# A change to a kernel

A Trainium2 kernel in Tile. Each change is traced through the code before it is run; then its result is given, and at the end why.

## The inputs

From the reference program:

~~~python
D_MODEL = 1024
BATCH = 1
SEQ = 1024
DEPTH = 1
POOL_WINDOWS = (2, 4, 8, 16)
POOL_WIDTH = D_MODEL // 2
POOL_GROUP = POOL_WIDTH // len(POOL_WINDOWS)
N_HEADS = 8
QK_NOPE = 64
QK_ROPE = 32
QK_HEAD = QK_NOPE + QK_ROPE
V_HEAD = 64
ATTN_WIDTH = N_HEADS * V_HEAD
Q_LORA = D_MODEL // 4
KV_LORA = D_MODEL // 8
MIX_WIDTH = POOL_WIDTH + ATTN_WIDTH
IN_SPLITS = (POOL_WIDTH, POOL_WIDTH, Q_LORA, KV_LORA, QK_ROPE, ATTN_WIDTH)
IN_WIDTH = sum(IN_SPLITS)
ROPE_THETA = 10000.0
Q_BLOCK = 128
EPS = 1e-6
kernel_name = "hybrid_pool_mla_adaln_encoder_layer"
_drawn_inputs = setup_inputs
def setup_inputs(seed: int = 0) -> dict:
    key = jax.random.key(seed)
    ks = jax.random.split(key, 20)
    L, D = DEPTH, D_MODEL
    nrm = lambda k, shape, fan: jax.random.normal(k, shape, jnp.float32) * fan ** -0.5
    gain = lambda k, shape: 1.0 + 0.05 * jax.random.normal(k, shape, jnp.float32)
    return {
        "x": jax.random.normal(ks[0], (BATCH, SEQ, D), jnp.float32),
        "c": jax.random.normal(ks[1], (BATCH, D), jnp.float32),
        "positions": jnp.tile(jnp.arange(SEQ, dtype=jnp.int32)[None, :], (BATCH, 1)),
        "ada_w": nrm(ks[2], (L, D, 3 * D), D) * 0.5,
        "ada_b": 0.02 * jax.random.normal(ks[3], (L, 3 * D), jnp.float32),
        "norm_g": gain(ks[4], (L, D)),
        "w_in": nrm(ks[5], (L, D, IN_WIDTH), D),
        "pool_w": nrm(ks[6], (L, len(POOL_WINDOWS), POOL_GROUP, POOL_GROUP), POOL_GROUP),
        "pool_scale": gain(ks[7], (L, POOL_WIDTH)),
        "g_q_lat": gain(ks[8], (L, Q_LORA)),
        "w_uq": nrm(ks[9], (L, Q_LORA, N_HEADS * QK_HEAD), Q_LORA),
        "g_kv_lat": gain(ks[10], (L, KV_LORA)),
        "w_ukv": nrm(ks[11], (L, KV_LORA, N_HEADS * (QK_NOPE + V_HEAD)), KV_LORA),
        "g_qnorm": gain(ks[12], (L, QK_HEAD)),
        "g_knorm": gain(ks[13], (L, QK_HEAD)),
        "w_out": nrm(ks[14], (L, MIX_WIDTH, D), MIX_WIDTH),
    }
def setup_inputs(seed=0):
    import zlib
    import numpy as np
    out = dict(_drawn_inputs(seed))
    spreads = {}
    factors = {'ada_b': 5.407,
     'norm_g': 5.913,
     'pool_scale': 8.0,
     'g_q_lat': 8.0,
     'w_uq': 4.902,
     'g_kv_lat': 8.0,
     'g_qnorm': 8.0,
     'g_knorm': 8.0}
    for name, (base, spread) in spreads.items():
        noise = np.random.default_rng([zlib.crc32(name.encode()), seed]).standard_normal(out[name].shape)
        drawn = base * np.exp(spread * noise) if base else spread * noise
        out[name] = __import__('jax').numpy.asarray(drawn.astype(out[name].dtype))
    for name, factor in factors.items():
        out[name] = (out[name] * factor).astype(out[name].dtype)
    return out
~~~

## The kernel

This version passes the check below.

~~~python
from contextlib import ExitStack
import concourse.bass as bass
import concourse.tile as tile
from concourse import mybir
from concourse._compat import with_exitstack
from concourse.masks import make_identity
F32 = mybir.dt.float32
F32R = mybir.dt.float32r
F16 = mybir.dt.float16
I32 = mybir.dt.int32
AF = mybir.ActivationFunctionType
ALU = mybir.AluOpType
AX = mybir.AxisListType
PSUM = bass.MemoryType.PSUM
P = 128
S = 1024
D = 1024
NK = 8
H = 8
LAT = 416
HD = 96
HW = 97
VW = 130
EPS = 1e-6
WINDOWS = (2, 4, 8, 16)
MAGIC = 12582912.0
TWO_PI_PARTS = (6.28125, 0.001934051513671875, 1.255422830581665e-06, 2.430839973754928e-10)
INV_2PI = 0.15915494309189535
GC = 384
XH = 6
XS = (0, 1)
YX = (1, 2)
SMK = 0
SQ = 512
TBK = 4
YS = (8, 9, 10, 11, 12, 13)
NF = 6
LAG = 6
RR = (2,)
RSP = (1, 2, 3, 4)
RSL = (1, 2, 3, 4)
AF0 = (1, 5)
AFL = (2, 6)
ON = (2, 2)
TS = (4, 6)
VH = (4, 5, 6, 7)
GTG = ("xl5", "xh6", "xl6", "xh7")
RT = ("xh4", "xl4", "xh5", "xh1")
LN2 = 0.6931471805599453
SM_AB, SM_NG, SM_GL, SM_PS, SM_INV, SM_EDGE, SM_N = 0, 24, 32, 35, 39, 55, 119
@with_exitstack
def body(ctx, tc, small, cond, xT, ada_sc, ada_sh, ada_gt, w_lat, w_fm, pool_w, w_uq, w_ukv, gains, pos, w_out, out):
    nc = tc.nc
    V, A, G, T, SY = nc.vector, nc.scalar, nc.gpsimd, nc.tensor, nc.sync
    def f32(ap):
        return ap.bitcast(F32)
    cp = ctx.enter_context(tc.tile_pool(name="const", bufs=1))
    wp = ctx.enter_context(tc.tile_pool(name="wring", bufs=2))
    xp = ctx.enter_context(tc.tile_pool(name="xsplit", bufs=1))
    def const(shape, name, dt=F32):
        return cp.tile(shape, dt, tag=name, name=name)
    sm = const([P, SM_N], "small")
    adab_s = sm[:, SM_AB:SM_AB + 24]
    ng_s = sm[:, SM_NG:SM_NG + 8]
    glat_s = sm[:, SM_GL:SM_GL + 3]
    ps_s = sm[:, SM_PS:SM_PS + 4]
    inv_s = sm[:, SM_INV:SM_INV + 16]
    edge_s = sm[:, SM_EDGE:SM_EDGE + 64]
    ident = const([P, P], "ident")
    make_identity(nc, ident)
    identr = const([P, P], "identr", F32R)
    V.tensor_copy(identr, ident)
    ones = const([P, P], "ones")
    V.memset(ones, 1.0)
    ebias = const([P, 1], "ebias")
    V.memset(ebias, 6.0 * LN2)
    ab1 = const([P, NK], "ab1")
    a_col = const([P, NK], "a_col")
    shift = const([P, NK], "shift")
    gate = const([P, NK], "gate")
    rstd = const([P, NK], "rstd")
    rb = const([P, S], "rb")
    bias_fm = const([P, 12], "bias_fm")
    vsc = const([P, 1], "vsc")
    ksc = const([P, 1], "ksc")
    esc = const([P, 1], "esc")
    nesc = const([P, 1], "nesc")
    xh = [xp.tile([P, S], F32R, tag=f"xh{k}", name=f"xh{k}") for k in range(NK)]
    xl = [xp.tile([P, S], F32R, tag=f"xl{k}", name=f"xl{k}") for k in range(NK)]
    def mod_col(dst, w, cb):
        V.scalar_tensor_tensor(w, w, 1.0, cb, ALU.mult, ALU.mult, accum_out=dst)
    def rsqrt0(y, v):
        V.tensor_scalar(y.bitcast(I32), v.bitcast(I32), 1, None, ALU.logical_shift_right)
        V.tensor_scalar(y.bitcast(I32), y.bitcast(I32), -1.0, 1597463007.0, ALU.mult, ALU.add)
    def rsqrt_(tmp, dst, ssq, n, d):
        v, t = tmp[:, 0, :n], tmp[:, 1, :n]
        V.tensor_scalar(v, ssq, 1.0 / d, EPS, ALU.mult, ALU.add)
        rsqrt0(dst, v)
        for _ in range(3):
            V.tensor_tensor(t, dst, dst, ALU.mult)
            V.scalar_tensor_tensor(t, t, -0.5, v, ALU.mult, ALU.mult)
            V.scalar_tensor_tensor(dst, t, 1.5, dst, ALU.add, ALU.mult)
    pre = ctx.enter_context(ExitStack())
    bank = pre.enter_context(tc.tile_pool(name="psB", bufs=7, space=PSUM))
    smallp = pre.enter_context(tc.tile_pool(name="psC", bufs=1, space=PSUM))
    def bk(name):
        return bank.tile([P, 512], F32, tag="b", name=name)
    def sbk(name):
        return smallp.tile([P, 512], F32, tag="sm", name=name)
    fm_ps = {}
    def fm_weights(i):
        raw = wp.tile([P, NK, P], F32, tag="raw", name=f"fraw{i}")
        SY.dma_start(raw, w_fm[i])
        hi = wp.tile([P, NK, P], F32R, tag="whi", name=f"whi{i}")
        lo = wp.tile([P, NK, P], F32R, tag="wlo", name=f"wlo{i}")
        for k in range(NK):
            ak = a_col[:, k:k + 1]
            A.activation(hi[:, k, :], raw[:, k, :], AF.Copy, scale=ak)
            V.scalar_tensor_tensor(lo[:, k, :], raw[:, k, :], ak, f32(hi[:, k, :]), ALU.mult, ALU.subtract)
        return raw, hi, lo
    def fm_bias(i, pb):
        G.tensor_tensor(pb, pb, shift.unsqueeze(2).broadcast_to([P, NK, P]), ALU.mult)
        for n in (4, 2, 1):
            G.tensor_tensor(pb[:, :n], pb[:, :n], pb[:, n:2 * n], ALU.add)
        psb = sbk(f"psb{i}")
        T.matmul(psb[:, 0:1], pb[:, 0, :], ones[:, 0:1], start=True, stop=True)
        V.tensor_copy(bias_fm[:, i:i + 1], psb[:, 0:1])
    def fm_mm(i, hi, lo, k0=0, k1=NK):
        if k0 == 0:
            fm_ps[i] = [bk(f"fps{i}_{n}") for n in range(2)]
        ps = fm_ps[i]
        for k in range(k0, k1):
            for j, (w, x_) in enumerate(((hi, xh), (hi, xl), (lo, xh))):
                for n in range(2):
                    T.matmul(ps[n], w[:, k, :], x_[k][:, n * 512:(n + 1) * 512],
                             start=(k == 0 and j == 0), stop=(k == NK - 1 and j == 2))
        return ps
    fm_w = {}
    def fm_tile(i):
        if i not in fm_w:
            fm_w[i] = fm_weights(i)
        raw, hi, lo = fm_w.pop(i)
        if i + 1 < 12:
            fm_w[i + 1] = fm_weights(i + 1)
        ps = fm_mm(i, hi, lo)
        fm_bias(i, raw)
        return ps
    tab = ctx.enter_context(ExitStack())
    tb = tab.enter_context(tc.tile_pool(name="tab", bufs=1, side="right"))
    TA = tb.tile([P, NK, 32], F32, tag="TA", name="TA")
    TB = tb.tile([P, NK, 32], F32, tag="TB", name="TB")
    krr = tb.tile([P, NK, 32], F32, tag="krr", name="krr")
    rqk = tb.tile([P, 2, NK, H], F32, tag="rqk", name="rqk")
    up = ctx.enter_context(ExitStack())
    mp = up.enter_context(tc.tile_pool(name="mid", bufs=1, side="right"))
    lat = mp.tile([P, NK, LAT], F32, tag="lat", name="lat")
    rlat = mp.tile([P, 2, NK], F32, tag="rlat", name="rlat")
    gn = rb[:, 704:896].rearrange("p (i c) -> p i c", i=2)
    ggk = mp.tile([P, 64], F32, tag="ggk", name="ggk")
    gqr, gkr = gn[:, 0, 64:], gn[:, 1, 64:]
    KA = krr
    KB = mp.tile([P, NK, 32], F32, tag="KB", name="KB")
    pos_i = mp.tile([P, NK], I32, tag="pos_i", name="pos_i")
    posf = mp.tile([P, NK], F32, tag="posf", name="posf")
    wu_tags = ("wuqh", "wuql", "wkvh", "wkvl")
    with ExitStack() as pa:
        ap = pa.enter_context(tc.tile_pool(name="pA", bufs=1))
        cb = ap.tile([P, D], F32, tag="cb", name="cb")
        SY.dma_start(sm, small)
        SY.dma_start(cb, cond)
        A.activation(cb, cb, AF.Silu)
        wlh = [ap.tile([P, LAT], F32R, tag=f"wlh{k}", name=f"wlh{k}") for k in range(NK)]
        wll = [ap.tile([P, LAT], F32R, tag=f"wll{k}", name=f"wll{k}") for k in range(NK)]
        wlr = [ap.tile([P, LAT], F32, tag=f"wlr{k}", name=f"wlr{k}") for k in range(NK)]
        sumsq = ap.tile([P, S], F32, tag="sumsq", name="sumsq")
        a_raw = ap.tile([P, NK], F32, tag="a_raw", name="a_raw")
        sh_raw = ap.tile([P, NK], F32, tag="sh_raw", name="sh_raw")
        NT1 = 7
        lps = [bk(f"lps{t}") for t in range(NT1)]
        def lat_mm(ps, t, k, passes=(0, 1, 2)):
            ts_ = slice(t * P, (t + 1) * P)
            for i in passes:
                l, r = ((xh, wlh), (xh, wll), (xl, wlh))[i]
                T.matmul(ps[:, :LAT], l[k][:, ts_], r[k], start=(k == 0 and i == 0),
                         stop=(k == NK - 1 and i == 2))
        ascs = []
        for k in range(NK):
            pool, tag = (wp, "raw") if k in (0, 1, 6, 7) else (mp, wu_tags[k - 2])
            ascs.append(pool.tile([P, D], F32, tag=tag, name=f"asc{k}"))
        def lat_prep(k):
            xr = ap.tile([P, S], F32, tag="xr", name=f"xr{k}", bufs=3)
            asc = ascs[k]
            SY.dma_start(asc, ada_sc[k])
            if k == 0:
                V.tensor_scalar(ab1, adab_s[:, 8:16], 1.0, None, ALU.add)
            SY.dma_start(xr, xT[k])
            SY.dma_start(wlr[k], w_lat[k])
            mod_col(a_raw[:, k:k + 1], asc, cb)
            V.tensor_scalar(a_col[:, k:k + 1], a_raw[:, k:k + 1], ab1[:, k:k + 1], ng_s[:, k:k + 1],
                            ALU.add, ALU.mult)
            A.activation(xh[k], xr, AF.Copy)
            G.tensor_tensor(xl[k], xr, f32(xh[k]), ALU.subtract)
            A.activation(wlh[k], wlr[k], AF.Copy, scale=a_col[:, k:k + 1])
            V.scalar_tensor_tensor(wll[k], wlr[k], a_col[:, k:k + 1], f32(wlh[k]), ALU.mult, ALU.subtract)
            return xr
        def lat_sq(k, xr):
            if k == 0:
                A.activation(sumsq, xr, AF.Square)
            else:
                sq = ap.tile([P, S], F32, tag="sq", name=f"sq{k}", bufs=2)
                A.activation(sq, xr, AF.Square)
                for eng, c_ in ((V, slice(0, SQ)), (G, slice(SQ, S))):
                    eng.tensor_tensor(sumsq[:, c_], sumsq[:, c_], sq[:, c_], ALU.add)
        def small_loads():
            SY.dma_start(gn, gains)
            SY.dma_start(pos_i, pos)
        def tables():
            V.tensor_tensor(ggk, gn[:, 0, 0:64], gn[:, 1, 0:64], ALU.mult)
            gm = rb[:, 512:704].rearrange("p (i c) -> p i c", i=3)
            p2 = ap.tile([P, 4], F32, tag="p2", name="p2")
            for i, g_ in enumerate((ggk, gqr, gkr)):
                n = g_.shape[1]
                V.scalar_tensor_tensor(gm[:, i, :n], g_, -1.0, g_, ALU.mult, ALU.max)
                V.tensor_reduce(p2[:, i:i + 1], gm[:, i, :n], AX.X, ALU.max)
            V.tensor_scalar(p2[:, 0:3], p2[:, 0:3], 1e-15, 1e15, ALU.max, ALU.min)
            V.tensor_scalar(p2[:, 0:3].bitcast(I32), p2[:, 0:3].bitcast(I32), 0x7F800000, None, ALU.bitwise_and)
            V.tensor_tensor(p2[:, 3:4], p2[:, 1:2], p2[:, 2:3], ALU.mult)
            V.tensor_tensor(p2[:, 3:4], p2[:, 3:4], p2[:, 0:1], ALU.max)
            V.tensor_scalar(esc, p2[:, 3:4], 1.0 / 1024.0, None, ALU.mult)
            V.tensor_scalar(nesc, p2[:, 3:4], -1.0 / 1024.0, None, ALU.mult)
            V.reciprocal(ksc, p2[:, 3:4])
            V.tensor_scalar(ksc, ksc, 8.0, None, ALU.mult)
            V.tensor_scalar(gkr, gkr, p2[:, 1:2], None, ALU.mult)
            V.reciprocal(p2[:, 1:2], p2[:, 1:2])
            V.tensor_scalar(gqr, gqr, p2[:, 1:2], None, ALU.mult)
            ang, kk, sn, cs = (rb[:, j * P:j * P + P].rearrange("p (t c) -> p t c", t=NK) for j in range(4))
            V.tensor_copy(posf, pos_i)
            V.tensor_tensor(ang, posf.unsqueeze(2).broadcast_to([P, NK, 16]),
                            inv_s.unsqueeze(1).broadcast_to([P, NK, 16]), ALU.mult)
            for m in (4096.0, 1.0):
                V.tensor_scalar(kk, ang, INV_2PI / m, MAGIC, ALU.mult, ALU.add)
                V.tensor_scalar(kk, kk, MAGIC, None, ALU.subtract)
                for part in TWO_PI_PARTS:
                    V.scalar_tensor_tensor(ang, kk, -part * m, ang, ALU.mult, ALU.add)
            V.tensor_scalar(ang, ang, 3.1415925, -3.1415925, ALU.min, ALU.max)
            V.scalar_tensor_tensor(kk, ang, -1.0, ang, ALU.mult, ALU.max)
            V.tensor_scalar(kk, kk, -1.0, 1.5707963267948966, ALU.mult, ALU.add)
            A.activation(sn, ang, AF.Sin)
            A.activation(cs, kk, AF.Sin)
            for ta, tb_, g in ((TA, TB, gqr), (KA, KB, gkr)):
                for hf in range(2):
                    c_ = slice(hf * 16, hf * 16 + 16)
                    gb = g[:, c_].unsqueeze(1).broadcast_to([P, NK, 16])
                    V.tensor_tensor(ta[:, :, c_], cs, gb, ALU.mult)
                    V.tensor_tensor(tb_[:, :, c_], sn, gb, ALU.mult)
        xrs = {0: lat_prep(0)}
        for k in range(NK):
            if k + 1 < NK:
                xrs[k + 1] = lat_prep(k + 1)
            for passes in ((0,), (1,), (2,)):
                for t in range(NT1):
                    lat_mm(lps[t], t, k, passes)
            lat_sq(k, xrs[k])
            if k == SMK:
                small_loads()
            if k == TBK:
                tables()
        for t in range(NT1):
            A.activation(lat[:, t, :], lps[t][:, :LAT], AF.Copy)
        fraw0, fhi0, flo0 = fm_weights(0)
        pst = sbk("pst")
        for t in range(NK):
            T.matmul(pst[:, t:t + 1], sumsq[:, t * P:(t + 1) * P], ones[:, 0:1], start=True, stop=True)
        rsqrt_(ap.tile([P, 2, NK], F32, tag="rx", name="rx"), rstd, pst[:, :NK], NK, D)
        lp7 = bk("lps7")
        for k in range(NK):
            lat_mm(lp7, 7, k)
        A.activation(lat[:, 7, :], lp7[:, :LAT], AF.Copy)
        for d in range(NK):
            if d < 4:
                ash = mp.tile([P, D], F32, tag=wu_tags[d], name=f"ash{d}")
            elif d < 7:
                ash = ap.tile([P, D], F32, tag="xr", name=f"ash{d}", bufs=3)
            else:
                ash = ap.tile([P, D], F32, tag="sq", name=f"ash{d}", bufs=2)
            SY.dma_start(ash, ada_sh[d])
            mod_col(sh_raw[:, d:d + 1], ash, cb)
        V.tensor_tensor(shift, sh_raw, adab_s[:, 0:8], ALU.add)
        fm_mm(0, fhi0, flo0, 0, 3)
        fm_mm(0, fhi0, flo0, 3, 5)
        for t in range(NK):
            dg = ap.tile([P, P], F32, tag="dg", name=f"dg{t}", bufs=3)
            V.tensor_scalar(dg, ident, rstd[:, t:t + 1], None, ALU.mult)
            if t % 4 == 0:
                pr = bk(f"pr{t}")
            T.matmul(pr[:, (t % 4) * P:(t % 4 + 1) * P], ones, dg, start=True, stop=True)
            if t % 4 == 3:
                A.activation(rb[:, (t - 3) * P:(t + 1) * P], pr, AF.Copy)
        fm_mm(0, fhi0, flo0, 5, 8)
        fm_w[1] = fm_weights(1)
        lacc = ap.tile([P, LAT], F32, tag="lacc", name="lacc")
        for k in range(NK):
            if k == 0:
                V.tensor_scalar(lacc, wlr[k], shift[:, 0:1], None, ALU.mult)
            else:
                V.scalar_tensor_tensor(lacc, wlr[k], shift[:, k:k + 1], lacc, ALU.mult, ALU.add)
        pbl = sbk("pbl")
        T.matmul(pbl[:, :LAT], ones, lacc, start=True, stop=True)
        lbias = lacc
        A.activation(lbias, pbl[:, :LAT], AF.Copy)
        lssq = const([P, 2, NK], "lssq")
        for t in range(NK):
            V.scalar_tensor_tensor(lat[:, t, :], lat[:, t, :], rstd[:, t:t + 1], lbias, ALU.mult, ALU.add)
            for j, (c0, c1) in enumerate(((0, 256), (256, 384))):
                jk = ap.tile([P, 256], F32, tag="ljk", name=f"ljk{t}{j}", bufs=2)
                A.activation(jk[:, :c1 - c0], lat[:, t, c0:c1], AF.Square, accum_out=lssq[:, j, t:t + 1])
        wuqh = mp.tile([P, 2, 768], F32R, tag="wuqh", name="wuqh")
        wuql = mp.tile([P, 2, 768], F32R, tag="wuql", name="wuql")
        wkvh = mp.tile([P, 1024], F32R, tag="wkvh", name="wkvh")
        wkvl = mp.tile([P, 1024], F32R, tag="wkvl", name="wkvl")
        for k in range(2):
            uqr = ap.tile([P, 768], F32, tag="xr", name=f"uqr{k}", bufs=3)
            SY.dma_start(uqr, w_uq[:, k, :])
            A.activation(wuqh[:, k, :], uqr, AF.Copy, scale=glat_s[:, k:k + 1])
            V.scalar_tensor_tensor(wuql[:, k, :], uqr, glat_s[:, k:k + 1], f32(wuqh[:, k, :]),
                                   ALU.mult, ALU.subtract)
        ukr = ap.tile([P, 1024], F32, tag="xr", name="ukr", bufs=3)
        SY.dma_start(ukr, w_ukv)
        A.activation(wkvh, ukr, AF.Copy, scale=glat_s[:, 2:3])
        V.scalar_tensor_tensor(wkvl, ukr, glat_s[:, 2:3], f32(wkvh), ALU.mult, ALU.subtract)
        rsqrt_(cp.tile([P, 2, NK], F32, tag="rq", name="rq"), rlat[:, 0, :], lssq[:, 0, :], NK, 256)
        rsqrt_(cp.tile([P, 2, NK], F32, tag="rk", name="rk"), rlat[:, 1, :], lssq[:, 1, :], NK, 128)
        sqv = ap.tile([P, 512], F32, tag="sq", name="sqv", bufs=2)
        A.activation(sqv, ukr[:, 512:], AF.Square, scale=glat_s[:, 2:3])
        pv = sbk("pv")
        T.matmul(pv, ones, sqv, start=True, stop=True)
        vmx = const([P, 1], "vmx")
        V.tensor_reduce(vmx, pv, AX.X, ALU.max)
        V.tensor_scalar(vmx, vmx, float(P), 1e-30, ALU.mult, ALU.max)
        vbits = const([P, 1], "vbits")
        rsqrt0(vbits, vmx)
        V.tensor_scalar(vbits.bitcast(I32), vbits.bitcast(I32), 0x7F800000, None, ALU.bitwise_and)
        V.tensor_scalar(vsc, vbits, 4096.0, None, ALU.mult)
        fm_bias(0, fraw0)
    qp = ctx.enter_context(tc.tile_pool(name="qkv", bufs=1, reuse_waits="tile"))
    QT = qp.tile([P, NK, H, HD], F32, tag="QT", name="QT")
    KT = qp.tile([P, NK, H, HD], F32, tag="KT", name="KT")
    VT = qp.tile([P, NK, H, VW], F16, tag="VT", name="VT")
    G.memset(VT[:, :, :, 64:65], 1.0)
    yp = [qp.tile([P, S], F32, tag="yp0", name="yp0")]
    upl = up.enter_context(tc.tile_pool(name="pU", bufs=1, side="right"))
    ssq = upl.tile([P, 2, NK, H], F32, tag="ssq", name="ssq")
    kr2 = upl.tile([P, NK], F32, tag="kr2", name="kr2")
    rkv = upl.tile([P, NK], F32, tag="rkv", name="rkv")
    V.tensor_scalar(rkv, rlat[:, 1, :], vsc, None, ALU.mult)
    def rope_key():
        V.tensor_tensor(KA, lat[:, :, 384:416], KA, ALU.mult)
        V.tensor_tensor(KB, lat[:, :, 384:416], KB, ALU.mult)
        V.tensor_tensor(krr[:, :, 0:16], KA[:, :, 0:16], KB[:, :, 16:32], ALU.subtract)
        V.tensor_tensor(krr[:, :, 16:32], KA[:, :, 16:32], KB[:, :, 0:16], ALU.add)
    def rb_mul(dst, ps):
        for n in range(2):
            V.tensor_tensor(dst[:, n * 512:(n + 1) * 512], ps[n], rb[:, n * 512:(n + 1) * 512], ALU.mult)
    def up_tr(t):
        pt = sbk(f"pt{t}")
        for j in range(3):
            T.transpose(pt[:, j * P:(j + 1) * P], lat[:, t, j * P:(j + 1) * P], ident)
        lth = upl.tile([P, 3, P], F32R, tag="lth", name=f"lth{t}", bufs=2)
        ltl = upl.tile([P, 3, P], F32R, tag="ltl", name=f"ltl{t}", bufs=2)
        p3 = pt[:, :384].rearrange("p (j c) -> p j c", j=3)
        A.activation(lth, p3, AF.Copy)
        V.tensor_tensor(ltl, p3, f32(lth), ALU.subtract)
        return lth, ltl
    def up_tok(t, lth, ltl):
        rq = rlat[:, 0, t:t + 1]
        rk = rlat[:, 1, t:t + 1]
        for n in range(2):
            pq = bk(f"pq{t}{n}")
            i = 0
            for j in range(2):
                for l, r in ((lth, wuqh), (lth, wuql), (ltl, wuqh)):
                    T.matmul(pq[:, :384], l[:, j, :], r[:, j, n * 384:(n + 1) * 384], start=(i == 0), stop=(i == 5))
                    i += 1
            pqv = pq[:, :384].rearrange("p (h d) -> p h d", h=4)
            A.activation(QT[:, t, n * 4:n * 4 + 4, :], pqv, AF.Copy, scale=rq)
            A.activation(pqv, pqv, AF.Square, scale=rq)
            V.tensor_reduce(ssq[:, 0, t, n * 4:n * 4 + 4], pqv, AX.X, ALU.add)
        pkv = []
        for n in range(2):
            pk = bk(f"pk{t}{n}")
            for i, (l, r) in enumerate(((lth, wkvh), (lth, wkvl), (ltl, wkvh))):
                T.matmul(pk, l[:, 2, :], r[:, n * 512:(n + 1) * 512], start=(i == 0), stop=(i == 2))
            pkv.append(pk.rearrange("p (h d) -> p h d", h=H))
        V.scalar_tensor_tensor(KT[:, t, :, 0:64], pkv[0], rk, ggk.unsqueeze(1).broadcast_to([P, H, 64]),
                               ALU.mult, ALU.mult)
        A.activation(pkv[0], pkv[0], AF.Square, scale=rk)
        V.tensor_reduce(ssq[:, 1, t, :], pkv[0], AX.X, ALU.add)
        A.activation(VT[:, t, :, 0:64], pkv[1], AF.Copy, scale=rkv[:, t:t + 1])
        V.scalar_tensor_tensor(VT[:, t, :, 65:129], pkv[1], rkv[:, t:t + 1], VT[:, t, :, 0:64],
                               ALU.mult, ALU.subtract)
        jk = upl.tile([P, 32], F32, tag="jk", name=f"jk{t}", bufs=2)
        A.activation(jk, lat[:, t, 384:416], AF.Square, accum_out=kr2[:, t:t + 1])
    def up_norm():
        V.tensor_tensor(ssq[:, 1], ssq[:, 1], kr2.unsqueeze(2).broadcast_to([P, NK, H]), ALU.add)
        tmp = upl.tile([P, 2, P], F32, tag="lth", name="rh", bufs=2)
        rsqrt_(tmp, rqk.rearrange("p a t h -> p (a t h)"), ssq.rearrange("p a t h -> p (a t h)"), 2 * NK * H, 96)
        V.tensor_scalar(rqk[:, 0], rqk[:, 0], 128.0 * HD ** -0.5, None, ALU.mult)
        V.tensor_scalar(rqk[:, 1], rqk[:, 1], ksc, None, ALU.mult)
    rb_mul(yp[0], fm_ps[0])
    raw, hi, lo = fm_w.pop(1)
    fm_mm(1, hi, lo, 0, 5)
    lt = up_tr(0)
    fm_mm(1, hi, lo, 5, 8)
    fm_bias(1, raw)
    for t in range(NK):
        if t == 2:
            fm_w[2] = fm_weights(2)
        nxt = up_tr(t + 1) if t + 1 < NK else None
        up_tok(t, *lt)
        lt = nxt
    A.activation(yp[0], yp[0], AF.Silu, bias=bias_fm[:, 0:1])
    rope_key()
    up_norm()
    up.close()
    gp = ctx.enter_context(tc.tile_pool(name="gates", bufs=1, reuse_waits="tile"))
    yp += [gp.tile([P, S], F32, tag=f"yp{i}", name=f"yp{i}") for i in range(1, 4)]
    dpx = ctx.enter_context(ExitStack())
    dp = dpx.enter_context(tc.tile_pool(name="pD", bufs=1, side="right", reuse_waits="tile"))
    def pool_sums(gi, ps):
        w = WINDOWS[gi]
        u = dp.tile([P, S + 16], F32, tag="t0", name=f"u{gi}")
        G.memset(u[:, 0:8], 0.0)
        G.memset(u[:, S + 8:], 0.0)
        uc = u[:, 8:S + 8]
        rb_mul(uc, ps)
        A.activation(uc, uc, AF.Identity, bias=bias_fm[:, 2 * gi + 1:2 * gi + 2])
        s_ = gp.tile([P, S + 16], F32, tag="gT0", name=f"s{gi}_0")
        G.tensor_tensor(s_[:, 1:S + 15], u[:, 0:S + 14], u[:, 1:S + 15], ALU.add)
        lo_, m = 1, 1
        for lev in range(gi):
            n_ = gp.tile([P, S + 16], F32, tag=f"gT{1 - lev % 2}", name=f"s{gi}_{lev + 1}")
            l2, h2 = lo_ + m, S + 16 - lo_ - m
            G.tensor_tensor(n_[:, l2:h2], s_[:, l2 - m:h2 - m], s_[:, l2 + m:h2 + m], ALU.add)
            s_, lo_, m = n_, l2, m * 2
        hw = w // 2
        V.tensor_tensor(s_[:, 8:8 + hw], s_[:, 8:8 + hw], edge_s[:, gi * 16:gi * 16 + hw], ALU.mult)
        V.tensor_tensor(s_[:, S + 8 - hw:S + 8], s_[:, S + 8 - hw:S + 8],
                        edge_s[:, gi * 16 + 8:gi * 16 + 8 + hw], ALU.mult)
        sc = s_[:, 8:S + 8]
        V.scalar_tensor_tensor(sc, sc, 1.0 / w, uc, ALU.mult, ALU.subtract)
        dh = gp.tile([P, S], F32R, tag="gT2", name=f"dh{gi}")
        dl = gp.tile([P, S], F32R, tag="gT3", name=f"dl{gi}")
        A.activation(dh, sc, AF.Copy)
        V.tensor_tensor(dl, sc, f32(dh), ALU.subtract)
        return dh, dl
    def pool_map(gi, dh, dl):
        pwr = dp.tile([P, P], F32, tag="pwr", name=f"pwr{gi}")
        SY.dma_start(pwr, pool_w[gi])
        pwh = dp.tile([P, P], F32R, tag="pwh", name=f"pwh{gi}")
        pwl = dp.tile([P, P], F32R, tag="pwl", name=f"pwl{gi}")
        V.tensor_copy(pwh, pwr)
        V.tensor_tensor(pwl, pwr, f32(pwh), ALU.subtract)
        sg = yp[gi]
        for n in range(2):
            c_ = slice(n * 512, (n + 1) * 512)
            pp = bk(f"pps{gi}{n}")
            for j, (w_, d_) in enumerate(((pwh, dh), (pwh, dl), (pwl, dh))):
                T.matmul(pp, w_, d_[:, c_], start=(j == 0), stop=(j == 2))
            V.scalar_tensor_tensor(sg[:, c_], pp, ps_s[:, gi:gi + 1], sg[:, c_], ALU.mult, ALU.mult)
    def up_tail(t):
        V.tensor_tensor(QT[:, t], QT[:, t], rqk[:, 0, t, :].unsqueeze(2).broadcast_to([P, H, HD]), ALU.mult)
        V.tensor_tensor(KT[:, t, :, 0:64], KT[:, t, :, 0:64],
                        rqk[:, 1, t, :].unsqueeze(2).broadcast_to([P, H, 64]), ALU.mult)
        V.tensor_tensor(KT[:, t, :, 64:], krr[:, t, :].unsqueeze(1).broadcast_to([P, H, 32]),
                        rqk[:, 1, t, :].unsqueeze(2).broadcast_to([P, H, 32]), ALU.mult)
        ra = dp.tile([P, H, 32], F32, tag="ra", name=f"ra{t}")
        rbt = dp.tile([P, H, 32], F32, tag="rbt", name=f"rbt{t}")
        V.tensor_tensor(ra, QT[:, t, :, 64:], TA[:, t, :].unsqueeze(1).broadcast_to([P, H, 32]), ALU.mult)
        V.tensor_tensor(rbt, QT[:, t, :, 64:], TB[:, t, :].unsqueeze(1).broadcast_to([P, H, 32]), ALU.mult)
        V.tensor_tensor(QT[:, t, :, 64:80], ra[:, :, 0:16], rbt[:, :, 16:32], ALU.subtract)
        V.tensor_tensor(QT[:, t, :, 80:96], ra[:, :, 16:32], rbt[:, :, 0:16], ALU.add)
    pend = None
    for gi in range(4):
        if gi == 0:
            up_tail(0)
        else:
            rb_mul(yp[gi], fm_tile(2 * gi))
            A.activation(yp[gi], yp[gi], AF.Silu, bias=bias_fm[:, 2 * gi:2 * gi + 1])
        ps = fm_tile(2 * gi + 1) if gi else fm_ps[1]
        if pend is not None:
            pool_map(*pend)
        pend = (gi, *pool_sums(gi, ps))
        if gi:
            up_tail(2 * gi - 1)
            up_tail(2 * gi)
    up_tail(7)
    gT = [None] * 4
    def gate_tile(i, ps):
        gT[i] = gp.tile([P, S], F32, tag=f"gT{i}", name=f"gT{i}")
        rb_mul(gT[i], ps)
        A.activation(gT[i], gT[i], AF.Silu, bias=bias_fm[:, 8 + i:9 + i])
    gate_tile(0, fm_tile(8))
    ps = fm_tile(9)
    pool_map(*pend)
    gate_tile(1, ps)
    dpx.close()
    tab.close()
    dpx = ctx.enter_context(ExitStack())
    dp = dpx.enter_context(tc.tile_pool(name="pD2", bufs=1, side="right", reuse_waits="tile"))
    ep = ctx.enter_context(tc.tile_pool(name="pE", bufs=2, reuse_waits="tile"))
    qs, ks = {}, {}
    srcs = {}
    def src_init(b, tiles):
        srcs[b] = tiles
        for w in range(2):
            V.memset(tiles[w][:, :, :, 0:1], 0.0)
            V.memset(tiles[w][:, :, :, HW:], 0.0)
        V.memset(tiles[1][:, 0, :, 0:1], 1.0)
    def conv_hi(h, w, t0=0, t1=NK):
        V.tensor_copy(srcs[h % 2][w][:, 0, t0:t1, 1:HW], (QT, KT)[w][:, t0:t1, h, :])
    def conv_lo(h, w, eng, t0=0, t1=NK):
        s_ = srcs[h % 2][w]
        eng.tensor_tensor(s_[:, 1, t0:t1, 1:HW], (QT, KT)[w][:, t0:t1, h, :], s_[:, 0, t0:t1, 1:HW], ALU.subtract)
    def turn(h, w):
        if w == 0 and h > 1:
            G.memset(srcs[h % 2][0][:, 0, 0:4, 0:1], 0.0)
        if h == 0:
            d_ = (dp.tile([P, 2, S], F16, tag="t2", name="q0") if w == 0 else
                  dp.tile([P, 2, S], F16, tag="t3", name="k0"))
        else:
            d_ = xp.tile([P, 2, S], F16, tag=f"x{'hl'[w]}{h % 3}", name=f"{'qk'[w]}{h}")
        SY.dma_start_transpose(d_.rearrange("p a (t c) -> p (a t) c", c=P),
                               srcs[h % 2][w].rearrange("p a t c -> p (a t c)"))
        (qs, ks)[w][h] = (d_[:, 0], d_[:, 1])
    mx0 = ep.tile([P, 4, 2], F32, tag="mx", name="mx0")
    def first_max(qt, n):
        ps = bk(f"rs0{qt}{n}")
        T.matmul(ps, qs[0][0][:HW, qt * P:(qt + 1) * P], ks[0][0][:HW, n * 512:(n + 1) * 512],
                 start=True, stop=True)
        V.tensor_reduce(mx0[:, qt, n:n + 1], ps, AX.X, ALU.max)
    def prep_max(h, qt):
        ps = rsp.tile([P, 2, 512], F32, tag="r", name=f"rs{h}{qt}")
        for n in range(2):
            T.matmul(ps[:, n], qs[h][0][:HW, qt * P:(qt + 1) * P], ks[h][0][:HW, n * 512:(n + 1) * 512],
                     start=True, stop=True)
        s_ = srcs[h % 2][0]
        V.tensor_reduce(s_[:, 0, qt, 0:1], ps, AX.XY, ALU.max, negate=True)
        if qt == 3:
            SY.dma_start_transpose(qs[h][0][:, 0:512].rearrange("p (t c) -> p t c", c=P),
                                   s_[:, 0, 0:4, :].rearrange("p t c -> p (t c)"))
    def first_row():
        nm = ep.tile([P, 4], F32R, tag="nm", name="nm0")
        V.tensor_reduce(nm, mx0, AX.X, ALU.max, negate=True)
        ps = bk("row0")
        for i in range(4):
            T.matmul(ps[0:1, i * P:(i + 1) * P], nm[:, i:i + 1], identr, start=True, stop=True)
        A.activation(qs[0][0][0:1, 0:512], ps[0:1, :], AF.Copy)
    src_init(0, [dp.tile([P, 2, NK, P], F16, tag=f"t{w}", name=f"src0{w}") for w in range(2)])
    for w in (1, 0):
        conv_hi(0, w)
        conv_lo(0, w, V)
        turn(0, w)
    gate_tile(2, fm_tile(10))
    raw, hi, lo = fm_w.pop(11)
    for j in range(8):
        ps = fm_mm(11, hi, lo, j, j + 1)
        if 2 <= j < 6:
            first_max(j - 2, 0)
            first_max(j - 2, 1)
        if j == 4:
            src_init(1, [xp.tile([P, 2, NK, P], F16, tag=f"x{a}3", name=f"src1{a}") for a in "hl"])
            for w in (1, 0):
                conv_hi(1, w)
                conv_lo(1, w, G)
                turn(1, w)
        if j == 6:
            first_row()
    fm_bias(11, raw)
    gT[3] = gp.tile([P, S], F32, tag="gT3", name="gT3")
    rb_mul(gT[3], ps)
    pre.close()
    ctx.enter_context(tc.manual_schedule())
    stp = ctx.enter_context(tc.tile_pool(name="psS", bufs=2, space=PSUM, reuse_waits="tile"))
    avp = ctx.enter_context(tc.tile_pool(name="psV", bufs=1, space=PSUM, reuse_waits="tile"))
    rsp = ctx.enter_context(tc.tile_pool(name="psR", bufs=1, space=PSUM, reuse_waits="tile"))
    jobs = [(h, st_ // 4, st_ % 4) for h in range(H) for st_ in range(8)]
    stt, pfs, pas, pts, bps = {}, {}, {}, {}, {}
    rings = {"a": [0, (xp, "xl5"), (xp, "xh6"), (xp, "xl6"), (xp, "xh7"), (wp, "whi")],
             "t": [0, (wp, "wlo"), (wp, "wlo"), (dp, "t2"), (dp, "t3")]}
    def a_tile(r, shape, name):
        ring = rings[r]
        pool, tag = ring[1 + ring[0] % (len(ring) - 1)]
        ring[0] += 1
        return pool.tile(shape, F16, tag=tag, name=name)
    def scores(i, n):
        h, hf, j = jobs[i]
        if n == 0:
            pool, tag = (rsp, "r") if hf and j in RR else (stp, "st")
            stt[i] = pool.tile([P, 2, 512], F32, tag=tag, name=f"st{h}{hf}{j}")
        qh_, ql_ = qs[h]
        kh_, kl_ = ks[h]
        if hf == 0:
            kt = j * 2 + n
            for a, (l, r) in enumerate(((kh_, qh_), (kh_, ql_), (kl_, qh_))):
                T.matmul(stt[i][:, n], l[:HW, kt * P:(kt + 1) * P], r[:HW, 0:512], start=(a == 0), stop=(a == 2))
            return
        qt = 4 + j
        for a, (l, r) in enumerate(((qh_, kh_), (qh_, kl_), (ql_, kh_))):
            T.matmul(stt[i][:, n], l[:HW, qt * P:(qt + 1) * P], r[:HW, n * 512:(n + 1) * 512],
                     start=(a == 0), stop=(a == 2))
        if n:
            bps[i] = ep.tile([P, 1], F32, tag="bp", name=f"bp{h}{j}")
            V.tensor_reduce(bps[i], stt[i], AX.XY, ALU.max)
            V.tensor_scalar(bps[i], bps[i], nesc, 6.0 * LN2, ALU.mult, ALU.add)
    def expo(i):
        h, hf, j = jobs[i]
        pfs[i] = xp.tile([P, 2, 512], F32, tag=("xh4", "xl4", "xh5")[i % 3], name=f"p{h}{hf}{j}")
        A.activation(pfs[i], stt.pop(i), AF.Exp, bias=bps.pop(i) if hf else ebias, scale=esc)
    def p_hi(i):
        h, hf, j = jobs[i]
        pas[i] = a_tile("a", [P, 2, 2, 512], f"ph{h}{hf}{j}")
        c_ = slice(0, GC if i % 8 in VH else 512)
        A.activation(pas[i][:, 0, :, c_], pfs[i][:, :, c_], AF.Copy)
    def p_lo(i, eng, c_):
        eng.tensor_tensor(pas[i][:, 1, :, c_], pfs[i][:, :, c_], pas[i][:, 0, :, c_], ALU.subtract)
    def p_turn(i):
        h, hf, j = jobs[i]
        if hf:
            pts[i] = a_tile("t", [P, 2 * NK, P], f"pt{h}{j}")
            SY.dma_start_transpose(pts[i], pas.pop(i).rearrange("p a n c -> p (a n c)"))
    avt = {}
    opair = {}
    def attend(i, n):
        h, hf, j = jobs[i]
        if j == 0 and n == 0:
            avt[0] = avp.tile([P, 2, 512], F32, tag="av", name=f"av{h}{hf}")
        def acc(qt, kt, hi, lo):
            o_ = avt[0][:, qt // 2, (qt % 2) * 256:(qt % 2) * 256 + 129]
            T.matmul(o_, hi, VT[:, kt, h, 0:129], start=kt == 0 and qt % 2 == 0, stop=False, skip_group_check=True)
            T.matmul(o_[:, 0:65], lo, VT[:, kt, h, 0:65], start=False, stop=kt == NK - 1, skip_group_check=True)
        if hf == 0:
            for qt in range(4):
                c_ = slice(qt * P, (qt + 1) * P)
                acc(qt, j * 2 + n, pas[i][:, 0, n, c_], pas[i][:, 1, n, c_])
            if n:
                pas.pop(i)
        else:
            for kt in range(4 * n, 4 * n + 4):
                acc(j, kt, pts[i][:, kt], pts[i][:, NK + kt])
    ovs = {}
    def out_copy(i):
        h, hf, _ = jobs[i]
        a4 = avt[0].rearrange("p b (i c) -> p (b i) c", i=2)
        ov = ovs[h, hf] = rb[:, hf * 512:hf * 512 + 260].rearrange("p (i c) -> p i c", i=4)
        A.activation(ov, a4[:, :, 64:129], AF.Copy)
        V.tensor_tensor(ov[:, :, 1:], a4[:, :, 0:64], ov[:, :, 1:], ALU.add)
    def out_norm(i):
        h, hf, _ = jobs[i]
        ov = ovs.pop((h, hf))
        rec = ep.tile([P, 4, 1], F32, tag="rec", name=f"rec{h}{hf}")
        V.tensor_scalar(rec, ov[:, :, 0:1], vsc, None, ALU.mult)
        V.reciprocal(rec, rec)
        if h % 2 == 0 and hf == 0:
            opair[0] = xp.tile([P, 2, 4, P], F32, tag="xl7", name=f"op{h}")
        V.tensor_tensor(opair[0][:, hf, :, (h % 2) * 64:(h % 2) * 64 + 64], ov[:, :, 1:],
                        rec.broadcast_to([P, 4, 64]), ALU.mult)
    last = []
    def out_tr(h, hfs, pt):
        for hf in hfs:
            for j in range(4):
                T.transpose(pt[:, hf, j * P:(j + 1) * P], opair[0][:, hf, j, :], ident)
        c_ = slice(hfs[0] * 512, hfs[-1] * 512 + 512)
        pv = pt[:, hfs[0]:hfs[-1] + 1].rearrange("p b c -> p (b c)")
        if h < H - 1:
            V.tensor_tensor(gT[h // 2][:, c_], pv, gT[h // 2][:, c_], ALU.mult)
        else:
            if not last:
                last.append(dp.tile([P, S], F32, tag="t0", name="ylast"))
            V.tensor_copy(last[0][:, c_], pv)
    yh, yl = [None] * NK, [None] * NK
    yq, yk = [], []
    def y_split(k, halves=(0, 1), parts=(0, 1)):
        if not yq:
            yq.append(qp.tile([P, 6, S], F32R, tag="QT", name="yq"))
            yk.append(qp.tile([P, 6, S], F32R, tag="KT", name="yk"))
        if 0 in halves and 0 in parts and k < 6:
            t_, j = (yq, yk)[k // 3][0], 2 * (k % 3)
            yh[k], yl[k] = t_[:, j], t_[:, j + 1]
        elif 0 in halves and 0 in parts:
            pool, th, tl = ((xp, "xh0", "xl0"), (dp, "t1", "t2"))[k - 6]
            yh[k] = pool.tile([P, S], F32R, tag=th, name=f"yh{k}")
            yl[k] = pool.tile([P, S], F32R, tag=tl, name=f"yl{k}")
        y = (yp + gT)[k]
        c_ = slice(halves[0] * 512, halves[-1] * 512 + 512)
        if 0 in parts:
            A.activation(yh[k][:, c_], y[:, c_], AF.Copy)
        if 1 in parts:
            V.tensor_tensor(yl[k][:, c_], y[:, c_], f32(yh[k][:, c_]), ALU.subtract)
    ow = {}
    def out_load(d):
        raw = wp.tile([P, NK, P], F32, tag="raw", name=f"oraw{d}")
        SY.dma_start(raw, w_out[d])
        ow[d] = [raw]
    def out_split(d, halves=(0, 1), parts=(0, 1), eng=V):
        if 0 in halves and 0 in parts:
            for m, tag in enumerate(("whi", "wlo")):
                ow[d].append(xp.tile([P, NK, P], F32R, tag=f"x{'hl'[m]}{d + 2}", name=f"o{tag}{d}") if d < 2 else
                             wp.tile([P, NK, P], F32R, tag=tag, name=f"o{tag}{d}"))
        raw, hi, lo = ow[d]
        c_ = slice(halves[0] * 4, halves[-1] * 4 + 4)
        if 0 in parts:
            A.activation(hi[:, c_], raw[:, c_], AF.Copy)
        if 1 in parts:
            eng.tensor_tensor(lo[:, c_], raw[:, c_], f32(hi[:, c_]), ALU.subtract)
    gc = {}
    def gate_cols(d):
        agt = xp.tile([P, D], F32, tag=GTG[d % 4], name=f"agt{d}")
        SY.dma_start(agt, ada_gt[d])
        gc[d] = agt
    extra = {}
    XE = G
    def at(h, step, f, *a):
        extra.setdefault((h, step), []).append((f, a))
    at(4, 0, out_load, 0)
    at(4, 0, out_load, 1)
    for n in range(2):
        for part in range(2):
            for d in range(2):
                at(XH + d, XS[part] + 4 * n, out_split, d, (n,), (part,), XE)
            at(6 + n, YX[part] + 4 - 4 * n, y_split, 0, (n,), (part,))
    xr, ps = {}, {}
    def res_load(d):
        xr[d] = xp.tile([P, S], F32, tag=RT[d % 4], name=f"xres{d}")
        SY.dma_start(xr[d], xT[d])
    def new(d):
        pool, tag = (stp, "st") if d % 3 else (rsp, "r")
        t_ = pool.tile([P, 2, 512], F32, tag=tag, name=f"ops{d}")
        ps[d] = [t_[:, 0], t_[:, 1]]
    def fill(d, k0, k1, ns=(0, 1)):
        hi, lo = ow[d][1:]
        for k in range(k0, k1):
            for j, (w_, y_) in enumerate(((hi, yh), (hi, yl), (lo, yh))):
                for n in ns:
                    T.matmul(ps[d][n], w_[:, k, :], y_[k][:, n * 512:(n + 1) * 512],
                             start=(k == 0 and j == 0), stop=(k == NK - 1 and j == 2))
    def out_end(d, n):
        c_ = slice(n * 512, n * 512 + 512)
        V.scalar_tensor_tensor(xr[d][:, c_], ps[d][n], gate[:, d:d + 1], xr[d][:, c_], ALU.mult, ALU.add)
        if d == NK - 1:
            SY.dma_start(out[d][:, c_], xr[d][:, c_])
        elif n:
            SY.dma_start(out[d], xr[d])
    at(7, 8, new, 0)
    for k in range(NF):
        at(7, 8 + k, fill, 0, k, k + 1)
    for k in range(1, 7):
        at(7, YS[k - 1], y_split, k)
    for i in range(len(jobs) + LAG + 1):
        live = i < len(jobs)
        h, step = i // 8, i % 8
        a_ = i - LAG
        av_ok = 0 <= a_ < len(jobs)
        rsu = RSP.index(step) if live and h + 1 < H and step in RSP else None
        e_ = i - 1 if 0 <= i - 1 < len(jobs) else None
        if 0 <= i - 3 < len(jobs):
            if (i - 3) % 8 in VH:
                V.tensor_copy(pas[i - 3][:, 0, :, GC:], pfs[i - 3][:, :, GC:])
            p_lo(i - 3, V, slice(GC, 512))
            pfs.pop(i - 3)
            p_turn(i - 3)
        if av_ok and step in AF0:
            attend(a_, 0)
            attend(a_, 1)
            if jobs[a_][2] == 3:
                out_copy(a_)
        if live:
            scores(i, 0)
        if rsu is not None and step not in RSL:
            prep_max(h + 1, rsu)
        if live and h + 2 < H and step < 4:
            c_ = (1 - step // 2, step % 2 * 4, step % 2 * 4 + 4)
            conv_hi(h + 2, *c_)
            conv_lo(h + 2, c_[0], G, *c_[1:])
        if live and h + 2 < H and step in TS:
            turn(h + 2, 1 - TS.index(step))
        for hf in range(2):
            for n_ in (a_ - ON[hf],) if live else range(a_ - ON[hf], a_):
                if 0 <= n_ < len(jobs) and jobs[n_][1:] == (hf, 3) and jobs[n_][:2] in ovs:
                    out_norm(n_)
        if e_ is not None and jobs[e_][1] == 0:
            expo(e_)
        if 0 <= i - 2 < len(jobs):
            p_hi(i - 2)
            p_lo(i - 2, G, slice(0, GC))
        if e_ is not None and jobs[e_][1]:
            expo(e_)
        if av_ok and step not in AF0 + AFL:
            attend(a_, 0)
        if live:
            scores(i, 1)
        if av_ok and step in AFL:
            attend(a_, 0)
        if rsu is not None and step in RSL:
            prep_max(h + 1, rsu)
        if av_ok and step not in AF0:
            attend(a_, 1)
            if jobs[a_][2] == 3:
                out_copy(a_)
        if live and step == 0 and h in (3, 5, 7):
            out_tr(h - 2, (0, 1), rsp.tile([P, 2, 512], F32, tag="r", name=f"yt{h}"))
        if i == 68:
            out_tr(H - 1, (0,), stp.tile([P, 2, 512], F32, tag="st", name="yt8"))
        for f, a in extra.pop((min(h, H - 1), i - 8 * min(h, H - 1)), []):
            f(*a)
    assert not extra
    fill(0, NF, 7)
    out_tr(H - 1, (1,), avp.tile([P, 2, 512], F32, tag="av", name="ytl"))
    A.activation(gT[3], gT[3], AF.Silu, bias=bias_fm[:, 11:12])
    cb2 = dp.tile([P, D], F32, tag="t3", name="cb2")
    SY.dma_start(cb2, cond)
    A.activation(cb2, cb2, AF.Silu)
    V.tensor_tensor(gT[3], last[0], gT[3], ALU.mult)
    y_split(7)
    for d in range(2):
        res_load(d)
    out_load(2)
    for d in range(4):
        gate_cols(d)
    new(1)
    fill(1, 0, 4)
    fill(0, 7, 8)
    for d in range(NK):
        mod_col(gate[:, d:d + 1], gc.pop(d), cb2)
        if d + 4 < NK:
            gate_cols(d + 4)
        if d == 3:
            out_split(2)
    V.tensor_tensor(gate, gate, adab_s[:, 16:24], ALU.add)
    fill(1, 4, 8)
    for d in range(2, NK):
        if d + 1 < NK:
            out_load(d + 1)
        res_load(d)
        new(d)
        if d == 2:
            fill(2, 0, 8)
            for n in range(2):
                out_end(0, n)
            out_split(3)
            for n in range(2):
                out_end(1, n)
                out_end(2, n)
            continue
        for ns in ((0,), (1,)) if d == NK - 1 else ((0, 1),):
            fill(d, 0, 8, ns)
        if d + 1 < NK:
            out_split(d + 1)
        for n in range(2):
            out_end(d, n)
_INV = [1.0, 0.5623413324356079, 0.3162277638912201, 0.17782793939113617, 0.10000000149011612,
        0.05623413249850273, 0.03162277489900589, 0.017782794311642647, 0.009999999776482582,
        0.005623413249850273, 0.003162277629598975, 0.0017782794311642647, 0.0010000000474974513,
        0.000562341301701963, 0.0003162277571391314, 0.00017782794020604342]
def _layout(x, c, positions, ada_w, ada_b, norm_g, w_in, pool_w, pool_scale, g_q_lat, w_uq,
            g_kv_lat, w_ukv, g_qnorm, g_knorm, w_out):
    import numpy as np
    def cols(v):
        return v.reshape(-1, P).T
    w = w_in[0]
    aw = ada_w[0]
    fm = []
    for g in range(4):
        fm += [512 + g * P, g * P]
    fm += [1440 + i * P for i in range(4)]
    ukv = w_ukv[0].reshape(P, H, 2, 64).transpose(0, 2, 1, 3).reshape(P, 1024)
    edge = np.ones((4, 16), np.float32)
    for g, win in enumerate(WINDOWS):
        for i in range(win // 2):
            edge[g, i] = win / (i + win // 2)
            edge[g, 8 + i] = win / (win - i)
    small = [cols(ada_b[0]), cols(norm_g[0]), cols(g_q_lat[0]), cols(g_kv_lat[0]), cols(pool_scale[0]),
             np.broadcast_to(np.array(_INV, np.float32), (P, 16)),
             np.broadcast_to(edge.reshape(1, 64), (P, 64))]
    a = dict(
        small=np.concatenate(small, axis=1),
        cond=np.broadcast_to(c, (P, D)),
        xT=x[0].T.reshape(NK, P, S),
        ada_sc=aw[:, D:2 * D].T.reshape(NK, P, D),
        ada_sh=aw[:, :D].T.reshape(NK, P, D),
        ada_gt=aw[:, 2 * D:].T.reshape(NK, P, D),
        w_lat=w[:, 1024:1440].reshape(NK, P, LAT),
        w_fm=np.stack([w[:, o:o + P].reshape(NK, P, P).transpose(1, 0, 2) for o in fm]),
        pool_w=pool_w[0],
        w_uq=w_uq[0].reshape(2, P, 768).transpose(1, 0, 2),
        w_ukv=ukv,
        gains=np.broadcast_to(np.stack([g_qnorm[0], g_knorm[0]]), (P, 2, HD)),
        pos=positions[0].reshape(NK, P).T,
        w_out=w_out[0].reshape(NK, P, NK, P).transpose(2, 1, 0, 3),
    )
    return {k: np.ascontiguousarray(v) for k, v in a.items()}
def kernel(**inputs):
    import numpy as _np
    import concourse.bacc as _bacc
    import concourse.tile as _tile
    from concourse.bass_utils import run_bass_kernel_spmd as _run
    arrays = _layout(**{k: _np.asarray(v) for k, v in inputs.items()})
    nc = _bacc.Bacc("TRN2", target_bir_lowering=False, num_devices=1)
    feed, args = {}, []
    for name, a in arrays.items():
        feed[f"in_{name}"] = a
        args.append(nc.dram_tensor(f"in_{name}", a.shape, mybir.dt.from_np(a.dtype), kind="ExternalInput").ap())
    args.append(nc.dram_tensor("out_0_dram", (NK, P, S), F32, kind="ExternalOutput").ap())
    with _tile.TileContext(nc) as tc:
        body(tc, *args)
    r = _run(nc, [feed], core_ids=[0])
    return r.results[0]["out_0_dram"].reshape(D, S).T.reshape(1, S, D)
~~~

## The check

Each version is built for the chip and then run in the instruction-level simulator with its race detector on. The run must end, and the outputs must be finite and agree with the reference within bounds. A version can fail by a data race, a semaphore race, a deadlock, NaN or inf, wrong values, a read of memory that it has not written, or a refusal by the build. The simulator fills memory that was never written with NaN and refuses most reads of bytes that still belong to an earlier tile. Tile gives a tile its slot at its first write; tiles of one tag take their slots in the order in which the code first writes them, while other ready work may be reordered; a deadlock over slots is found when the kernel is built. The race detector takes semaphore waits and drains, with what follows from them, as order. Queue order serves between TensorE's matmuls and transposes, except in the row-tile case below; on another engine it does not order a compute instruction's write after an earlier compute instruction's read, whatever the distance. It also counts as data races, when nothing orders them, two engines on one PSUM bank and 32-partition quadrant, reads included; two matmuls from different row tiles of one tiling mode into one bank and quadrant; and two Pool instructions in which different Q7 cores both read or both write the same 16 partitions, the cores being counted from each operand's start partition. A wait on an engine's compute instruction covers its earlier compute instructions. Most reads of SBUF or PSUM bytes last written under another tensor's name are refused, padding included.

## Change 1, to the kernel above

~~~diff
--- before.py
+++ after.py
@@ -26,7 +26,8 @@
 MAGIC = 12582912.0
 TWO_PI_PARTS = (6.28125, 0.001934051513671875, 1.255422830581665e-06, 2.430839973754928e-10)
 INV_2PI = 0.15915494309189535
-GC = 384
+GC = (384, 384, 384, 384, 448, 448, 448, 448)
+HC = (512, 512, 512, 512, 384, 384, 384, 384)
 XH = 6
 XS = (0, 1)
 YX = (1, 2)
@@ -43,7 +44,6 @@
 AFL = (2, 6)
 ON = (2, 2)
 TS = (4, 6)
-VH = (4, 5, 6, 7)
 GTG = ("xl5", "xh6", "xl6", "xh7")
 RT = ("xh4", "xl4", "xh5", "xh1")
 LN2 = 0.6931471805599453
@@ -619,7 +619,7 @@
     def p_hi(i):
         h, hf, j = jobs[i]
         pas[i] = a_tile("a", [P, 2, 2, 512], f"ph{h}{hf}{j}")
-        c_ = slice(0, GC if i % 8 in VH else 512)
+        c_ = slice(0, HC[i % 8])
         A.activation(pas[i][:, 0, :, c_], pfs[i][:, :, c_], AF.Copy)
     def p_lo(i, eng, c_):
         eng.tensor_tensor(pas[i][:, 1, :, c_], pfs[i][:, :, c_], pas[i][:, 0, :, c_], ALU.subtract)
@@ -763,9 +763,10 @@
         rsu = RSP.index(step) if live and h + 1 < H and step in RSP else None
         e_ = i - 1 if 0 <= i - 1 < len(jobs) else None
         if 0 <= i - 3 < len(jobs):
-            if (i - 3) % 8 in VH:
-                V.tensor_copy(pas[i - 3][:, 0, :, GC:], pfs[i - 3][:, :, GC:])
-            p_lo(i - 3, V, slice(GC, 512))
+            c_ = HC[(i - 3) % 8]
+            if c_ < 512:
+                V.tensor_copy(pas[i - 3][:, 0, :, c_:], pfs[i - 3][:, :, c_:])
+            p_lo(i - 3, V, slice(GC[(i - 3) % 8], 512))
             pfs.pop(i - 3)
             p_turn(i - 3)
         if av_ok and step in AF0:
@@ -791,7 +792,7 @@
             expo(e_)
         if 0 <= i - 2 < len(jobs):
             p_hi(i - 2)
-            p_lo(i - 2, G, slice(0, GC))
+            p_lo(i - 2, G, slice(0, GC[(i - 2) % 8]))
         if e_ is not None and jobs[e_][1]:
             expo(e_)
         if av_ok and step not in AF0 + AFL:
~~~

### Trace

1. The hunks, in order.
   - Constants: scalar `GC = 384` becomes a tuple of eight, 384 for indices 0-3 and 448 for 4-7. New tuple `HC` is 512 for 0-3 and 384 for 4-7.
   - `VH` is removed.
   - `p_hi`: the ScalarE copy into `pas[i][:, 0]` covers columns `0:HC[i % 8]`.
   - Loop head, job i-3: the VectorE copy covers columns `c_:` with `c_ = HC[...]`, and VectorE's `p_lo` covers `GC[...]:512`.
   - Loop middle, job i-2: GpSimd's `p_lo` covers `0:GC[...]`.
   - Buffers touched: the F16 tiles of ring "a" (`xl5`, `xh6`, `xl6`, `xh7`, `whi`) and the F32 `pfs` tiles. No PSUM, no explicit semaphore and no shape changes.

2. Names. Does any use of `VH`, or of `GC` as a scalar, remain? `VH` stood in `p_hi` and in the loop head, and both are rewritten. `GC` stood in `p_hi`, twice in the copy line, and in the two `p_lo` calls; all are replaced. The loop head now assigns `c_`. In the same body, `c_ = (1 - step // 2, ...)` is assigned immediately before its own use by `conv_hi(h + 2, *c_)`, and the loop-head value is not read after that. `p_hi` has its own local `c_`. The names close.

3. Job index against tuple index. `jobs` has 64 entries with `h = i // 8`, `hf = (i % 8) // 4`, `j = i % 4`. So indices 0-3 are hf 0 and 4-7 are hf 1. Indices are `(i-2) % 8` and `(i-3) % 8`, taken only under bounds checks from 0, so none leaves the tuple.

4. First trip, job 0 (index 0): HC 512, GC 384.
   - At i = 2, `p_hi(0)` makes ScalarE write hi columns 0:512 from `pfs[0]`, which `expo(0)` wrote at i = 1.
   - Then `p_lo(0, G, slice(0, 384))` reads hi 0:384, all written one line above.
   - At i = 3, `c_ = 512`, so no copy is made, and VectorE's `p_lo` covers 384:512.
   - Lo is complete: 0:384 plus 384:512. Jobs 1 to 3 are the same. This half of the table is the old behaviour exactly.

5. Job 4 (h 0, hf 1, j 0), index 4: HC 384, GC 448. The two cut points now differ, and the GpSimd range reaches past the ScalarE range by 64 columns. Who writes hi columns 384:448 before GpSimd reads them?
   - At i = 6, in the middle of the body: `p_hi(i - 2)` is `p_hi(4)`. It creates `pas[4]` with `a_tile("a", [P, 2, 2, 512], ...)` and issues `A.activation(pas[i][:, 0, :, c_], ...)` over columns 0:384, for both n = 0 and n = 1.
   - The next line is `p_lo(i - 2, G, slice(0, GC[(i - 2) % 8]))`, that is `slice(0, 448)`. It expands to `eng.tensor_tensor(pas[i][:, 1, :, c_], pfs[i][:, :, c_], pas[i][:, 0, :, c_], ALU.subtract)`, so `in1` is hi columns 0:448 for both n.
   - The copy that fills hi 384:512 is `V.tensor_copy(pas[i - 3][:, 0, :, c_:], ...)`. For job 4 it runs when i - 3 = 4, so at i = 7, one iteration later in the text.
   - Nothing between the creation of `pas[4]` and the GpSimd line writes hi 384:448. The columns are read before their only writer.

6. Could the dependency tracker place the VectorE copy first? The read stands earlier in program order than the write. Tile derives the relations from the access history in that order, so this pair is a write-after-read: VectorE's copy waits for GpSimd's subtraction. `tc.manual_schedule()` has been entered before this loop; nothing printed there supplies the missing order. The tracking fixes the wrong direction rather than hiding it, so the pair is ordered and is not an unordered race.

7. What do those bytes hold? Ring "a" is used once per job: job 0 takes `xl5`, 1 `xh6`, 2 `xl6`, 3 `xh7`, and job 4 takes `(wp, "whi")`. Pool `wp` has two slots per tag. Earlier holders of `whi` are the F32R tiles `whi0` to `whi11`, each [P, 8, 128], or 4096 bytes per partition. `pas[4]` is 2·2·512 F16, also 4096 bytes. Both `whi` slots were fully written by those earlier weights.
   - Columns 384:448 of hi, n = 0, are bytes 768 to 896 of the slot. For n = 1 they are bytes 1792 to 1920.
   - They still carry the bytes last written under `whi10` or `whi11`, since `pas[4]` has written only bytes 0:768 and 1024:1792.
   - The check refuses most reads of bytes last written under another tensor's name. The GpSimd instruction for job 4 makes that read on every schedule.

8. Does a middle or last job differ? Job 5 has ring position 5 % 5 = 0, so it uses `xl5`, last held by `pas[0]`: the same stale read under `ph000`'s name. Job 63 is index 7 and likewise reads 384:448 ahead of the copy at i = 66. All 32 hf 1 jobs are affected; job 4 comes first.

9. Consequence if the read were let through. Lo columns 384:448 would be `pfs` minus a stale value, and VectorE's `p_lo` at i = 7 covers only `slice(448, 512)`, so nothing rewrites them. `p_turn` would carry that into `pts`, and `attend` would add the lo product. Values would be wrong or NaN, but the refusal comes sooner.

10. Remaining points.
   - Operand legality: the GpSimd instruction touches SBUF only, with F32 and F16 inputs as before. The Trainium skill's GPSIMD page forbids PSUM, and none is used here.
   - Partition start is 0 for every operand, so Q7 cores keep their own 16 partitions.
   - VectorE's copy 384:512 followed by its `p_lo` 448:512 is a same-engine read-after-write, with the write first in program order; Tile supplies the semaphore.
   - `pfs.pop(i - 3)` still follows its last reader.
   - No space changes, and no wait cycle is added: VectorE waits on GpSimd, which waits on ScalarE's `p_hi` and `expo`.

11. Weighing. The build should go through, since shapes, engines and slots are unchanged. The certain fault is step 5: at i = 6 GpSimd reads hi columns 384:448 of job 4 while they still hold `whi` weight bytes, and the writer comes at i = 7. Wrong values or NaN rank behind it as later effects. The forecast is a refusal in the simulator for a read of another tile's data.

Verdict before the run: it reads memory that it has not written, or goes out of bounds (chance of passing: 2 in 100).

### Result

The version read memory that it had not written, or went out of bounds.

~~~text
RuntimeError: Attempt to read data for sbuf tensor ph010_2457 (id: 295) accessed memory that's potentially conflicting with
  - whi10_2029 (line 114, id: 261)
~~~

## Trying a fix

Step 7 found this: `ph010_2457` is job 4's tile and `whi10_2029` the weight tile before it. GpSimd's range must lie within ScalarE's columns. Raising the last four `HC` entries to 448 supplies that for all eight indices, keeps GpSimd's larger share, and leaves the copy where it is.

~~~diff
--- before.py
+++ after.py
@@ -28,5 +28,5 @@
 INV_2PI = 0.15915494309189535
 GC = (384, 384, 384, 384, 448, 448, 448, 448)
-HC = (512, 512, 512, 512, 384, 384, 384, 384)
+HC = (512, 512, 512, 512, 448, 448, 448, 448)
 XH = 6
 XS = (0, 1)
~~~

For indices 4 to 7 ScalarE now writes hi 0:448 before GpSimd subtracts over 0:448, and VectorE fills hi 448:512 before its own subtraction there. Both halves are covered once, without a gap. Indices 0 to 3 stay as they were. No tile, slot or instruction is added; the instruction order equals the passing version's with another cut, so a hidden second fault is unlikely. A pass is expected. Chance of passing: 96 in 100.

The patched version passed the check.

The pass confirms that ScalarE's cut at 448 cures the stale read; the patched version was not run on a chip. The try's "GpSimd's range must lie within ScalarE's columns" is too strict: a VectorE copy placed before GpSimd's `p_lo` would also serve. Given up is the separate hi cut of 384: columns 384:448 move from VectorE's copy to ScalarE. No order is added, and no other place needs mending.

## Why change 1 failed

The deciding rule, a refusal to read bytes last written under another tensor's name, comes from the stated check. In the passing kernel the single `GC` was both ScalarE's cut and GpSimd's end in the hf 1 jobs, which protected these lines.

A chip would be harmed (not run): lo columns 384:448 would be `pfs` minus stale bytes, and VectorE's `p_lo` rewrites only 448:512. The patched version lacks that effect too.

The trace in hindsight. Step 5 decided it. Step 7 rightly put job 4 in `whi`; the message settles which of its two weight tiles was there. Recounted: bytes 768 to 896 and 1792 to 1920, the copy at i = 66 for job 63, 32 affected jobs, and job 5 in `xl5` after job 0 all hold. Step 6 leans on Tile's tracking and on `manual_schedule`, whose body is not printed; the runs show only that the stale read occurred and that it is gone in the patched version. Step 9's wrong values were not reached, so they remain not run.

To carry over. When one split point shared by several engines becomes separate tables, check for each index that every reader's range is covered by writes placed earlier in the code, here GpSimd's end against ScalarE's cut and the iteration of the filling copy.
